# A change to a kernel

A Trainium2 kernel in raw Bass. Each change is traced through the code before it is run; then its result is given, and at the end why.

## The inputs

From the reference program:

~~~python
D_MODEL = 1024
BATCH = 1
SEQ = 256
DEPTH = 2
HEAD_DIM = 64
MIX_HEADS = D_MODEL // HEAD_DIM
A_HEADS = MIX_HEADS // 2
B_HEADS = MIX_HEADS - A_HEADS
C_HEADS = MIX_HEADS
C_KV_HEADS = max(1, C_HEADS // 8)
A_WIDTH = A_HEADS * HEAD_DIM
B_WIDTH = B_HEADS * HEAD_DIM
C_WIDTH = C_HEADS * HEAD_DIM
C_KV_WIDTH = C_KV_HEADS * HEAD_DIM
EVEN_IN = 4 * A_WIDTH + 4 * B_WIDTH
ODD_IN = 2 * C_WIDTH + 2 * C_KV_WIDTH
DILATED_PAIRS = ((128, 1), (512, 4), (2048, 16))
MOBA_BLOCK = 256
MOBA_TOPK = 3
MOBA_QCHUNK = 32
C_WINDOW = 128
BAND_BLOCK = 128
ROPE_THETA = 10000.0
NORM_EPS = 1e-6
NEG_INF = -1e30
N_EVEN = (DEPTH + 1) // 2
N_ODD = DEPTH // 2
kernel_name = "hybrid_dilated_moba_swa_sink_trunk"
_drawn_inputs = setup_inputs
def setup_inputs(seed: int = 0) -> dict:
    key = jax.random.key(seed)
    ks = jax.random.split(key, 16)
    def normal(k, shape, scale):
        return jax.random.normal(k, shape, jnp.float32) * scale
    def gain(k, shape):
        return 1.0 + 0.05 * jax.random.normal(k, shape, jnp.float32)
    return {
        'x': normal(ks[0], (BATCH, SEQ, D_MODEL), 1.0),
        'norm_even': gain(ks[1], (N_EVEN, D_MODEL)),
        'w_in_even': normal(ks[2], (N_EVEN, D_MODEL, EVEN_IN), D_MODEL ** -0.5),
        'w_out_even': normal(ks[3], (N_EVEN, A_WIDTH + B_WIDTH, D_MODEL), (A_WIDTH + B_WIDTH) ** -0.5),
        'qnorm_a': gain(ks[4], (N_EVEN, HEAD_DIM)),
        'knorm_a': gain(ks[5], (N_EVEN, HEAD_DIM)),
        'qnorm_b': gain(ks[6], (N_EVEN, HEAD_DIM)),
        'knorm_b': gain(ks[7], (N_EVEN, HEAD_DIM)),
        'norm_odd': gain(ks[8], (N_ODD, D_MODEL)),
        'w_in_odd': normal(ks[9], (N_ODD, D_MODEL, ODD_IN), D_MODEL ** -0.5),
        'w_out_odd': normal(ks[10], (N_ODD, C_WIDTH, D_MODEL), C_WIDTH ** -0.5),
        'qnorm_c': gain(ks[11], (N_ODD, HEAD_DIM)),
        'knorm_c': gain(ks[12], (N_ODD, HEAD_DIM)),
        'sinks_c': normal(ks[13], (N_ODD, C_HEADS), 1.0),
    }
def setup_inputs(seed=0):
    import zlib
    import numpy as np
    out = dict(_drawn_inputs(seed))
    spreads = {}
    factors = {'norm_even': 4.13,
     'qnorm_a': 8.0,
     'knorm_a': 8.0,
     'qnorm_b': 8.0,
     'knorm_b': 8.0,
     'norm_odd': 5.367,
     'qnorm_c': 8.0,
     'knorm_c': 8.0,
     'sinks_c': 20.188}
    for name, (base, spread) in spreads.items():
        noise = np.random.default_rng([zlib.crc32(name.encode()), seed]).standard_normal(out[name].shape)
        drawn = base * np.exp(spread * noise) if base else spread * noise
        out[name] = __import__('jax').numpy.asarray(drawn.astype(out[name].dtype))
    for name, factor in factors.items():
        out[name] = (out[name] * factor).astype(out[name].dtype)
    return out
~~~

## The kernel

This version passes the check below. Parts that the changes do not touch are left out, as marked.

~~~python
from contextlib import ExitStack
import numpy as np
import concourse.bass as bass
from concourse import mybir
F32 = mybir.dt.float32
F32R = mybir.dt.float32r
ALU = mybir.AluOpType
ACT = mybir.ActivationFunctionType
AX_X = mybir.AxisListType.X
P = 128
S = 256
T = S // P
D = 1024
K = D // P
HD = 64
HA = 8
HC = 16
NCOL = 512
CH = NCOL // HD
VW = HD + 1
EPS = 1e-6
NEG = -1e30
BIG = 3e38
ROPE_THETA = 10000.0
WINDOW = 128
CHUNKS = ([(n, NCOL) for n in ("qA", "kA", "vA", "qB", "kB", "vB", "zA", "zB", "o0", "o1")]
          + [("kvC", 256)] + [(n, NCOL) for n in ("qC0", "qC1", "zC0", "zC1", "p0", "p1")])
CHUNK = {n: i for i, (n, _) in enumerate(CHUNKS)}
PIECE = 1024
KPP = [PIECE // w for _, w in CHUNKS]
PIECES = [K // kpp for kpp in KPP]
FIRST_PIECE = [sum(PIECES[:i]) for i in range(len(CHUNKS))]
N_PIECES = sum(PIECES)
PER_DMA = 2
N_DMAS = N_PIECES // PER_DMA
RAW = 3
RING = 9
UNITS = [(c, t) for c in ("qA", "kA", "vA", "qB", "kB", "vB", "zA", "zB") for t in range(T)]
# ... lines 39 to 42 left out
UNIT = {u: i for i, u in enumerate(UNITS)}
def is_out(u):
    return UNITS[u][0][0] in "op"
QK = [u for u, (c, _) in enumerate(UNITS) if c[0] in "qk"]
ZU = [u for u, (c, _) in enumerate(UNITS) if c[0] == "z"]
VU = [u for u, (c, _) in enumerate(UNITS) if c[0] == "v"]
STAGED = [u for u in range(len(UNITS)) if u in QK or u in ZU]
PROJ = [u for u in range(len(UNITS)) if not is_out(u)]
OUTS = [u for u in range(len(UNITS)) if is_out(u)]
PARTS = {"q": 2, "k": 2, "v": 2, "z": 2, "o": 2, "p": 2, "kvC": 1, "qC0": 2, "qC1": 4, "zC0": 4, "zC1": 4}
SLOTS = []
for _u, (_c, _t) in enumerate(UNITS):
    _n = PARTS[_c] if _c in PARTS else PARTS[_c[0]]
    if _c in ("o0", "p0") and _t == 0:
        SLOTS += [(_u + j, i, _n) for i in range(_n) for j in range(2)]
    elif not (_c in ("o1", "p1") and _t == 0):
        SLOTS += [(_u, i, _n) for i in range(_n)]
N_SLOTS = len(SLOTS)
BEGIN = {u: min(n for n, s in enumerate(SLOTS) if s[0] == u) for u in range(len(UNITS))}
END = {u: max(n for n, s in enumerate(SLOTS) if s[0] == u) for u in range(len(UNITS))}
def end(chunk, t):
    return END[UNIT[chunk, t]]
STEPS = [("A", h) for h in range(HA)] + [("B", h) for h in range(HA)] + [("C", h) for h in range(HC)]
N_STEPS = len(STEPS)
SCORE_SLOTS = [end("kA", 1) + d for d in (4, 5, 7, 8, 10, 11, 13, 14)]
SCORE_SLOTS += [end("kB", 1) + 4 + d for d in range(HA)]
SCORE_SLOTS += [end("qC0", 1) + 6 + d for d in range(HC)]
TURN_SLOTS = [n + (2 if STEPS[s][0] == "C" else 1) for s, n in enumerate(SCORE_SLOTS)]
STEP_AT = {n: s for s, n in enumerate(SCORE_SLOTS)}
PROBS_AT = {n: s for s, n in enumerate(TURN_SLOTS)}
VALUE_AT = {n + 1: s for s, n in enumerate(TURN_SLOTS)}
assert len(STEP_AT) == len(PROBS_AT) == N_STEPS
PROBS = 3
TURN_AT = {}
for _i, _u in enumerate(QK):
    TURN_AT.setdefault(END[_u] + (5 if UNITS[_u] == ("qC0", 1) else 3), []).append(_i)
BATCHES = [(phase, t, half) for phase in range(4) for t in range(T) for half in range(2)]
BATCH = {b: i for i, b in enumerate(BATCHES)}
BATCH_AT = {0: [(0, 0, 0), (0, 0, 1)], 1: [(0, 1, 0), (0, 1, 1)],
            end("zB", 0) + 1: [(1, 0, 0)],
            end("zB", 1) + 3: [(1, 0, 1)], end("zB", 1) + 4: [(1, 1, 0), (1, 1, 1)],
            BEGIN[UNIT["o1", 1]]: [(2, 0, 0), (2, 0, 1)],
# ... lines 85 to 87 left out
BATCH_AT = {n: [BATCH[b] for b in bs] for n, bs in BATCH_AT.items()}
GATE_AT = {BEGIN[UNIT["zB", 0]]: [(0, 0, 0)], BEGIN[UNIT["zB", 0]] + 1: [(0, 1, 0)],
# ... lines 90 to 92 left out
GATES = [g for n in sorted(GATE_AT) for g in GATE_AT[n]]
JOBS = []
for _n in range(N_SLOTS):
# ... lines 96 to 98 left out
JOB = {j: i for i, j in enumerate(JOBS)}
def last_use(piece):
    c = max(i for i in range(len(CHUNKS)) if FIRST_PIECE[i] <= piece)
    return max(UNIT[CHUNKS[c][0], t] for t in range(T))
def split_slots():
    out = {-1: list(range(5))}
    p = 5
    for n in range(N_SLOTS):
        out[n] = []
        while p < N_PIECES and (p < RING or END[last_use(p - RING)] < n):
            c = max(i for i in range(len(CHUNKS)) if FIRST_PIECE[i] <= p)
            use = min(BEGIN[UNIT[CHUNKS[c][0], t]] for t in range(T))
            if len(out[n]) >= (1 if use > n + 2 else 2):
                break
            out[n].append(p)
            p += 1
    assert p == N_PIECES
    return out
SPLIT_AT = split_slots()
def bass_hybrid_dilated_moba_swa_sink_trunk(nc, x_d, w_d, gains_d, heads_d, cos_d, sin_d, masks_d, sinks_d, out_d):
    with ExitStack() as ctx:
        def sb(name, shape, dt=F32):
            return ctx.enter_context(nc.sbuf_tensor(name, shape, dt))
        def pb(name):
            return ctx.enter_context(nc.psum_tensor(name, [P, 512], F32))
        def sem(name):
            return ctx.enter_context(nc.semaphore(name))
        x_sb = sb("x_sb", [P, T, D])
        gains = sb("gains", [P, D])
        head_g = sb("head_g", [P, 2, 6, HD])
        cos_sb = sb("cos_sb", [P, T, HD])
        sin_sb = sb("sin_sb", [P, T, HD])
# ... lines 131 to 134 left out
        sinks = sb("sinks", [P, HC])
        neg_sinks = sb("neg_sinks", [P, HC])
        ident = sb("ident", [P, P])
        minus_half = sb("minus_half", [P, CH])
        raw = sb("raw", [P, RAW, PER_DMA, PIECE])
        w_hi = sb("w_hi", [P, RING, PIECE], F32R)
        w_lo = sb("w_lo", [P, RING, PIECE], F32R)
        a_hi = sb("a_hi", [P, K, S], F32R)
        a_lo = sb("a_lo", [P, K, S], F32R)
        act_src = sb("act_src", [P, T, D])
# ... lines 145 to 169 left out
        sc = [pb(f"sc{i}") for i in range(2)]
        tp = [pb(f"tp{i}") for i in range(2)]
        ob = [pb(f"ob{i}") for i in range(2)]
        x_in = [sem(f"x_in{t}") for t in range(T)]
        gain_in = [sem(f"gain_in{i}") for i in range(2)]
        gain_done = sem("gain_done")
        heads_in = sem("heads_in")
        tables_in = sem("tables_in")
        masks_in = sem("masks_in")
        first_in = sem("first_in")
        raw_in = [sem(f"raw_in{i}") for i in range(RAW)]
        hi_done = sem("hi_done")
        lo_done = sem("lo_done")
        const_done = sem("const_done")
        gp_chain = sem("gp_chain")
        dve_chain = sem("dve_chain")
        sumsq_done = sem("sumsq_done")
        rstd_done = sem("rstd_done")
        normed = sem("normed")
        turned = sem("turned")
        a_hi_done = sem("a_hi_done")
        a_lo_done = sem("a_lo_done")
        proj_done = sem("proj_done")
        out_added = sem("out_added")
# ... lines 194 to 209 left out
        sink_done = sem("sink_done")
        gated = sem("gated")
        stored = sem("stored")
        y_flat = y[:].rearrange("p t h d -> p (t h d)")
        block = ctx.enter_context(nc.Block())
        def parts_of(name):
            c = CHUNK[name]
            return CHUNKS[c][1], KPP[c], FIRST_PIECE[c]
        def probs_in_sbuf(eng, s):
            if s < HA:
                eng.wait_ge(probs_counted, s + 1)
            else:
                eng.wait_ge(probs_copied, s - HA + 1)
        def bank_free(eng, j):
            if j >= 2:
                kind, i = JOBS[j - 2]
                if kind == "turn":
                    eng.wait_ge(qk_ready, i + 1)
                elif kind == "probs":
                    probs_in_sbuf(eng, i)
                else:
                    eng.wait_ge(a_lo_done, i + 1)
        def query_scale(mixer, h, t):
            col = {"A": 0, "B": 2, "C": 4 + 2 * (h // CH)}[mixer] + t
            return r_qry[:, col, h % CH:h % CH + 1]
        def q_of(mixer, h):
            side = HD * (h % 2)
            return qk_t[side:side + HD, {"A": 0, "B": 8, "C": 0}[mixer] + h // 2, :]
# ... lines 238 to 246 left out
        SCORES_NEED = {"A": QK.index(UNIT["kA", 1]), "B": QK.index(UNIT["kB", 1]),
                       "C0": QK.index(UNIT["qC0", 1]), "C1": QK.index(UNIT["qC1", 1])}
        @block.sync
        def _(sp):
            sp.dma_start(y_flat[0:1, 0:D], gains_d[:, 0:D]).then_inc(gain_in[0], 16)
            sp.dma_start(x_sb[:, 0, :], x_d[0:P, :]).then_inc(x_in[0], 16)
            sp.dma_start(raw[:, 0, 0, :], w_d[0, :, 0:PIECE]).then_inc(first_in, 16)
            sp.dma_start(x_sb[:, 1, :], x_d[P:S, :]).then_inc(x_in[1], 16)
            sp.dma_start(raw[:, 0, 1, :], w_d[0, :, PIECE:2 * PIECE]).then_inc(raw_in[0], 16)
            for d in range(1, N_DMAS):
                if d >= RAW:
                    sp.wait_ge(lo_done, PER_DMA * (d - RAW + 1))
                sp.dma_start(raw[:, d % RAW, :, :].rearrange("p a n -> p (a n)"),
                             w_d[d, :, :]).then_inc(raw_in[d % RAW], 16)
                if d == 1:
                    sp.dma_start(y_flat[0:1, D:D + 12 * HD], heads_d).then_inc(heads_in, 16)
                    sp.dma_start(cos_sb[:], cos_d.rearrange("(t p) n -> p t n", p=P)).then_inc(tables_in, 16)
                    sp.dma_start(sin_sb[:], sin_d.rearrange("(t p) n -> p t n", p=P)).then_inc(tables_in, 16)
                if d == 3:
                    sp.dma_start(masks[:], masks_d[:, 0:6 * P].rearrange("p (m n) -> p m n", m=3)
                                 ).then_inc(masks_in, 16)
                    sp.dma_start(count_t[:], masks_d[:, 6 * P:9 * P]).then_inc(masks_in, 16)
                    sp.dma_start(sinks[:], sinks_d.to_broadcast([P, HC])).then_inc(masks_in, 16)
                if d == 4:
                    sp.wait_ge(normed, 4)
                    sp.dma_start(gains[:], gains_d[:, D:2 * D].to_broadcast([P, D])).then_inc(gain_in[1], 16)
            for i, u in enumerate(OUTS[4:]):
                name, t = UNITS[u]
                c = int(name[1]) * NCOL
                sp.wait_ge(out_added, 4 + i + 1)
                sp.dma_start(out_d[t * P:(t + 1) * P, c:c + NCOL], x_sb[:, t, c:c + NCOL]).then_inc(stored, 16)
            sp.wait_ge(stored, 16 * 4)
        @block.gpsimd
        def _(pool):
            steps = [0]
            def chain(ins):
                steps[0] += 1
                ins.then_inc(gp_chain, 1)
                pool.wait_ge(gp_chain, steps[0])
            chain(nc.gpsimd.memset(minus_half[:], -0.5))
            chain(nc.gpsimd.memset(ident[:], 0.0))
            pool.wait_ge(gain_in[0], 16)
            nc.gpsimd.partition_broadcast(gains[:], y_flat[0:1, 0:D], P).then_inc(gain_done, 1)
            nc.gpsimd.affine_select(out=ident[:], in_=ident[:], compare_op=ALU.not_equal, fill=1.0, base=0,
                                    pattern=[[-1, P]], channel_multiplier=1).then_inc(const_done, 1)
            for v in (va, vb, vc):
                nc.gpsimd.memset(v[:, :, :, HD:VW], 2.0).then_inc(const_done, 1)
            def row_norm(i):
                pool.wait_ge(sumsq_done, 2 * (i + 1))
                chain(nc.gpsimd.tensor_tensor(ms[:, i:i + 1], ssq[:, i, 0:1], ssq[:, i, 1:2], ALU.add))
                chain(nc.gpsimd.tensor_scalar(ms[:, i:i + 1], ms[:, i:i + 1], 1.0 / D, EPS, ALU.mult, ALU.add))
                chain(nc.gpsimd.tensor_tensor(rstd[:, i:i + 1], ms[:, i:i + 1], minus_half[:, 0:1], ALU.pow))
                nc.gpsimd.tensor_scalar(half_rstd[:, i:i + 1], rstd[:, i:i + 1], 0.5, None,
                                        ALU.mult).then_inc(rstd_done, 1)
            def head_norm(i):
                u = QK[i]
                name, t = UNITS[u]
                n = 2 if name == "kvC" else CH
                pool.wait_ge(msq_done, i + 1)
                if i >= 2:
                    pool.wait_ge(rotated, i - 1)
                    pool.wait_ge(qk_rstd, i - 1)
                chain(nc.gpsimd.tensor_scalar(r_tmp[:, i % 2, 0:n], msq[:, i % 2, 0:n], 1.0 / HD, EPS,
                                              ALU.mult, ALU.add))
                if name[0] == "k":
                    nc.gpsimd.tensor_tensor(r_key[:, i % 2, 0:n], r_tmp[:, i % 2, 0:n], minus_half[:, 0:n],
                                            ALU.pow).then_inc(qk_rstd, 1)
                else:
                    col = {"qA": 0, "qB": 2, "qC0": 4, "qC1": 6}[name] + t
                    chain(nc.gpsimd.tensor_tensor(r_qry[:, col, :], r_tmp[:, i % 2, :], minus_half[:], ALU.pow))
                    nc.gpsimd.tensor_scalar(r_qry[:, col, :], r_qry[:, col, :], -float(HD) ** -0.5, None,
                                            ALU.mult).then_inc(qk_rstd, 1)
            row_norm(0)
            row_norm(1)
            pool.wait_ge(heads_in, 16)
            chain(nc.gpsimd.partition_broadcast(head_g[:].rearrange("p a b n -> p (a b n)"),
                                                y_flat[0:1, D:D + 12 * HD], P))
            pool.wait_ge(tables_in, 32)
            for t in range(T):
                for dst, src, g in ((rope_c, cos_sb, 0), (rope_s, sin_sb, 1)):
                    nc.gpsimd.tensor_tensor(dst[:, t, :, :], head_g[:, g, :, :],
                                            src[:, t:t + 1, :].to_broadcast([P, 6, HD]),
                                            ALU.mult).then_inc(const_done, 1)
            qk_end = {}
            for i, u in enumerate(QK):
                qk_end.setdefault(END[u] + 1, []).append(i)
            for n in range(N_SLOTS):
                for i in qk_end.get(n, []):
                    head_norm(i)
                for t in range(T):
                    if n == END[UNIT["o1", t]] + 1:
                        row_norm(2 + t)
        @block.scalar
        def _(act):
            def sum_squares(i, half):
                t = i % 2
                if half == 0 and i < 2:
                    act.wait_ge(x_in[t], 16)
                n = 2 * i + half
                if n >= 1:
                    act.wait_ge(sumsq_done, n)
                if i >= 2:
                    act.wait_ge(head_copied, HC)
                nc.scalar.activation(ob[0][:], x_sb[:, t, half * NCOL:(half + 1) * NCOL], ACT.Square,
                                     accum_out=ssq[:, i, half:half + 1]).then_inc(sumsq_done, 1)
            def split_hi(p):
                d = p // PER_DMA
                if p == 0:
                    act.wait_ge(first_in, 16)
                else:
                    act.wait_ge(raw_in[d % RAW], 16 * (d // RAW + 1))
                if p >= RING:
                    act.wait_ge(proj_done, last_use(p - RING) + 1)
                nc.scalar.activation(w_hi[:, p % RING, :], raw[:, d % RAW, p % PER_DMA, :],
                                     ACT.Copy).then_inc(hi_done, 1)
            def batch_hi(b):
                phase, t, half = BATCHES[b]
                act.wait_ge(turned, b + 1)
                if phase > 0:
                    before = {1: UNIT["zB", t], 2: UNIT["o1", t], 3: UNIT["zC1", t]}[phase]
                    act.wait_ge(proj_done, before + 1)
                nc.scalar.activation(a_hi[:, 4 * half:4 * half + 4, t * P:(t + 1) * P],
                                     tp[JOB["batch", b] % 2][:].rearrange("p (k n) -> p k n", k=4),
                                     ACT.Copy).then_inc(a_hi_done, 1)
            def read_unit(u):
                name, t = UNITS[u]
                act.wait_ge(proj_done, u + 1)
                bank = acc[u % 2]
                row = 2 * int(u > UNIT["o1", 1]) + t
                act.wait_ge(rstd_done, row + 1)
                scale, half_scale = rstd[:, row:row + 1], half_rstd[:, row:row + 1]
                if u in STAGED:
                    e = STAGED.index(u)
                    if e >= 2:
                        former = STAGED[e - 2]
                        if former in QK:
                            act.wait_ge(rotated, QK.index(former) + 1)
                        else:
                            act.wait_ge(silu_done, ZU.index(former) + 1)
                    width = 2 * HD if name == "kvC" else NCOL
                    nc.scalar.activation(stage[:, e % 2, 0:width], bank[:, 0:width], ACT.Copy, scale=scale)
                    if name == "kvC":
                        nc.scalar.activation(vc[:, t, :, 0:HD],
                                             bank[:, width:2 * width].rearrange("p (h d) -> p h d", h=2),
                                             ACT.Copy, scale=scale).then_inc(v_ready, 1)
                    fn, scale = (ACT.Tanh, half_scale) if name[0] == "z" else (ACT.Square, scale)
                    nc.scalar.activation(stage2[:, e % 2, 0:width], bank[:, 0:width], fn,
                                         scale=scale).then_inc(staged, 1)
                else:
                    v = va if name == "vA" else vb
                    nc.scalar.activation(v[:, t, :, 0:HD], bank[:].rearrange("p (h d) -> p h d", h=HA),
                                         ACT.Copy, scale=scale).then_inc(v_ready, 1)
            def copy_turned(i):
                name, t = UNITS[QK[i]]
                act.wait_ge(qk_turned, i + 1)
                cols = slice(t * P, (t + 1) * P)
                bank = tp[JOB["turn", i] % 2]
                if name == "kvC":
                    nc.scalar.activation(kc_t[:, cols], bank[:, 0:P], ACT.Copy).then_inc(qk_ready, 1)
                else:
                    at = {"qA": 0, "kA": 4, "qB": 8, "kB": 12, "qC0": 0, "qC1": 4}[name]
                    if name[1] == "C":
                        act.wait_ge(scores_done, HA)
                    nc.scalar.activation(qk_t[:, at:at + 4, cols], bank[:].rearrange("p (k n) -> p k n", k=4),
                                         ACT.Copy).then_inc(qk_ready, 1)
# ... lines 412 to 421 left out
            def copy_probs(s):
                act.wait_ge(probs_turned, s + 1)
                if s >= 2:
                    act.wait_ge(head_done, s - 1)
                nc.scalar.activation(probs_t[:, s % 2, :], tp[JOB["probs", s] % 2][:, 0:3 * P],
                                     ACT.Copy).then_inc(probs_copied, 1)
            assert SPLIT_AT[-1] == [0, 1, 2, 3, 4]
            batch_hi(0)
            batch_hi(1)
            split_hi(0)
            split_hi(1)
            batch_hi(2)
            batch_hi(3)
            split_hi(2)
            for t in range(T):
                sum_squares(t, 0)
                sum_squares(t, 1)
            split_hi(3)
            split_hi(4)
            for n in range(N_SLOTS):
                for i in TURN_AT.get(n, []):
                    copy_turned(i)
                if n in PROBS_AT and PROBS_AT[n] >= HA:
                    copy_probs(PROBS_AT[n])
                for b in BATCH_AT.get(n, []):
                    if b >= 4:
                        batch_hi(b)
                for u in range(len(UNITS)):
                    if n == END[u] + 1 and not is_out(u):
                        read_unit(u)
                if n in STEP_AT:
# ... lines 453 to 461 left out
        def _(pe):
            def project(n):
# ... lines 464 to 468 left out
                if part == 0:
                    if u >= 2:
# ... lines 471 to 474 left out
                        else:
                            pe.wait_ge(v_ready, VU.index(u - 2) + 1)
                for k in range(K * part // parts, K * (part + 1) // parts):
                    p = first + k // kpp
                    if k % 4 == 0:
                        pe.wait_ge(a_lo_done, BATCH[phase, t, k // 4] + 1)
                    if k % kpp == 0 or k == K * part // parts:
                        pe.wait_ge(lo_done, p + 1)
                    cols = slice((k % kpp) * width, (k % kpp + 1) * width)
                    hi, lo = w_hi[:, p % RING, cols], w_lo[:, p % RING, cols]
# ... lines 485 to 526 left out
                last.then_inc(qk_turned, 1)
            def turn_batch(b):
                phase, t, half = BATCHES[b]
                if phase in (0, 2):
                    pe.wait_ge(normed, 2 * phase + 2 * t + half + 1)
                else:
                    pe.wait_ge(gated, GATES.index((phase // 2, t, half)) + 1)
                bank_free(pe, JOB["batch", b])
                for j in range(4):
                    c = half * NCOL + j * P
                    last = nc.tensor.transpose(tp[JOB["batch", b] % 2][:, j * P:(j + 1) * P],
                                               act_src[:, t, c:c + P], ident[:])
                last.then_inc(turned, 1)
            pe.wait_ge(const_done, 4)
            for n in range(N_SLOTS):
                for i in TURN_AT.get(n, []):
# ... lines 543 to 553 left out
        def _(dve):
            steps = [0]
            def chain(ins):
                steps[0] += 1
                ins.then_inc(dve_chain, 1)
                dve.wait_ge(dve_chain, steps[0])
            def split_lo(p):
                dve.wait_ge(hi_done, p + 1)
                nc.vector.tensor_tensor(w_lo[:, p % RING, :], raw[:, p // PER_DMA % RAW, p % PER_DMA, :],
                                        w_hi[:, p % RING, :].bitcast(F32), ALU.subtract).then_inc(lo_done, 1)
            def apply_gain(layer, t, half):
                cols = slice(half * NCOL, (half + 1) * NCOL)
                if layer == 0:
                    dve.wait_ge(gain_done, 1)
                    dve.wait_ge(x_in[t], 16)
                else:
                    dve.wait_ge(gain_in[1], 16)
                    dve.wait_ge(out_added, 2 * t + half + 1)
                    dve.wait_ge(turned, BATCH[1, t, 1] + 1)
                nc.vector.tensor_tensor(act_src[:, t, cols], x_sb[:, t, cols], gains[:, cols],
                                        ALU.mult).then_inc(normed, 1)
            def batch_lo(b):
                _, t, half = BATCHES[b]
                dve.wait_ge(a_hi_done, b + 1)
                cols = slice(t * P, (t + 1) * P)
                nc.vector.tensor_tensor(a_lo[:, 4 * half:4 * half + 4, cols],
                                        tp[JOB["batch", b] % 2][:].rearrange("p (k n) -> p k n", k=4),
                                        a_hi[:, 4 * half:4 * half + 4, cols].bitcast(F32),
                                        ALU.subtract).then_inc(a_lo_done, 1)
            def rotate(u):
                name, t = UNITS[u]
                i, e = QK.index(u), STAGED.index(u)
# ... lines 586 to 589 left out
                if i >= 2:
                    dve.wait_ge(qk_rstd, i - 1)
                    dve.wait_ge(qk_turned, i - 1)
                if i == 0:
                    dve.wait_ge(const_done, 8)
                nc.vector.tensor_reduce(msq[:, i % 2, 0:n],
                                        stage2[:, e % 2, 0:w].rearrange("p (h d) -> p h d", h=n),
                                        AX_X, ALU.add).then_inc(msq_done, 1)
# ... lines 598 to 617 left out
            def silu(u):
                name, t = UNITS[u]
                e, half = STAGED.index(u), ["zA", "zB", "zC0", "zC1"].index(name) % 2
                dve.wait_ge(staged, e + 1)
                dve.wait_ge(turned, BATCH[0 if name in ("zA", "zB") else 2, t, 1] + 1)
                nc.vector.scalar_tensor_tensor(out=act_src[:, t, half * NCOL:(half + 1) * NCOL],
                                               in0=stage2[:, e % 2, :], scalar=1.0, in1=stage[:, e % 2, :],
                                               op0=ALU.add, op1=ALU.mult).then_inc(silu_done, 1)
            def gate(layer, t, half):
                heads = slice(half * CH, (half + 1) * CH)
                dve.wait_ge(head_copied, HC * layer + CH * (half + 1))
                dve.wait_ge(silu_done, ZU.index(UNIT[[["zA", "zB"], ["zC0", "zC1"]][layer][half], t]) + 1)
                g = act_src[:, t, half * NCOL:(half + 1) * NCOL].rearrange("p (h d) -> p h d", h=CH)
                nc.vector.tensor_tensor(g, g, y[:, t, heads, 0:HD], ALU.mult).then_inc(gated, 1)
            def mask(s):
                mixer, h = STEPS[s]
                c = s if s < HC else s - HC
                m = masks[:, "ABC".index(mixer), :]
                need = mixer if mixer != "C" else f"C{h // CH}"
                dve.wait_ge(scores_done, s + 1)
                dve.wait_ge(qk_rstd, SCORES_NEED[need] + 1)
                if s >= PROBS:
                    dve.wait_ge(probs_turned, s - PROBS + 1)
                first = BIG if mixer != "C" else neg_sinks[:, h:h + 1]
                for t, cols, mk in ((0, slice(0, P), m[:, P:2 * P]), (1, slice(P, 3 * P), m)):
                    last = nc.vector.tensor_tensor_reduce(out=probs[:, s % PROBS, cols], in0=sc[s % 2][:, cols], in1=mk,
                                                          scale=query_scale(mixer, h, t), scalar=first,
                                                          op0=ALU.add, op1=ALU.min, accum_out=neg_m[:, c, t:t + 1])
                last.then_inc(masked, 1)
# ... lines 647 to 653 left out
            def copy_head(s):
                c = s if s < HC else s - HC
                o = ob[s % 2][:, 0:2 * VW].rearrange("p (t d) -> p t d", t=T)
                dve.wait_ge(head_done, s + 1)
                if s == 0:
                    dve.wait_ge(const_done, 8)
                if s >= HC:
                    dve.wait_ge(gated, 4)
                    dve.wait_ge(sink_done, c + 1)
# ... lines 663 to 670 left out
            def add_residual(u):
                name, t = UNITS[u]
                c = int(name[1]) * NCOL
                dve.wait_ge(proj_done, u + 1)
                if name[0] == "p":
                    dve.wait_ge(normed, 8)
                nc.vector.tensor_tensor(x_sb[:, t, c:c + NCOL], x_sb[:, t, c:c + NCOL], acc[u % 2][:],
                                        ALU.add).then_inc(out_added, 1)
            apply_gain(0, 0, 0)
            apply_gain(0, 0, 1)
            batch_lo(0)
            batch_lo(1)
            split_lo(0)
            apply_gain(0, 1, 0)
            split_lo(1)
            apply_gain(0, 1, 1)
            batch_lo(2)
            batch_lo(3)
            for p in (2, 3, 4):
                split_lo(p)
            dve.wait_ge(masks_in, 48)
            chain(nc.vector.tensor_scalar(neg_sinks[:], sinks[:], -1.0, None, ALU.mult))
            for n in range(N_SLOTS):
                if n in STEP_AT:
                    mask(STEP_AT[n])
# ... lines 696 to 700 left out
                    if not (n == END[UNIT["zC1", 1]] + 1 and t == 1):
                        gate(layer, t, half)
                for b in BATCH_AT.get(n, []):
                    if b >= 4:
                        batch_lo(b)
                for u in range(len(UNITS)):
                    if n == END[u] + 1:
# ... lines 708 to 710 left out
                            silu(u)
                        elif is_out(u):
                            add_residual(u)
                            if UNITS[u][0][0] == "o":
                                apply_gain(1, UNITS[u][1], int(UNITS[u][0][1]))
                if n == END[UNIT["zC1", 1]] + 1:
                    gate(1, 1, 1)
                for p in SPLIT_AT[n]:
# ... lines 719 to 724 left out
    cols = (heads[:, None] * HD + np.arange(HD)[None, :]).reshape(-1)
# ... lines 726 to 733 left out
        half = slice(i * NCOL, (i + 1) * NCOL)
# ... lines 735 to 751 left out
    return (np.concatenate([cos, cos], axis=1).astype(np.float32),
            np.concatenate([-sin, sin], axis=1).astype(np.float32), np.ascontiguousarray(m))
def kernel(**inputs):
# ... lines 755 to 761 left out
    arrays = {
        "x": a["x"][0],
        "w": w,
        "gains": np.concatenate([a["norm_even"][0], a["norm_odd"][0]])[None, :],
        "heads": np.concatenate(g + swapped)[None, :],
        "cos": cos,
        "sin": sin,
# ... lines 769 to 773 left out
    args = [nc.dram_tensor(f"in_{k}", v.shape, mybir.dt.from_np(v.dtype), kind="ExternalInput").ap()
            for k, v in arrays.items()]
    out = nc.dram_tensor("out", (S, D), F32, kind="ExternalOutput").ap()
# ... lines 777 to 780 left out
~~~

## The check

Each version is built for the chip and then run in the instruction-level simulator with its race detector on. The run must end, and the outputs must be finite and agree with the reference within bounds. A version can fail by a data race, a semaphore race, a deadlock, NaN or inf, wrong values, a read of memory that it has not written, or a refusal by the build. The simulator fills memory that was never written with NaN and refuses most reads of bytes that still belong to an earlier tile.

## Change 1, to the kernel above

~~~diff
--- before.py
+++ after.py
@@ -47,9 +47,8 @@
 ZU = [u for u, (c, _) in enumerate(UNITS) if c[0] == "z"]
 VU = [u for u, (c, _) in enumerate(UNITS) if c[0] == "v"]
 STAGED = [u for u in range(len(UNITS)) if u in QK or u in ZU]
-PROJ = [u for u in range(len(UNITS)) if not is_out(u)]
 OUTS = [u for u in range(len(UNITS)) if is_out(u)]
-PARTS = {"q": 2, "k": 2, "v": 2, "z": 2, "o": 2, "p": 2, "kvC": 1, "qC0": 2, "qC1": 4, "zC0": 4, "zC1": 4}
+PARTS = {"qA": 4, "q": 2, "k": 2, "v": 2, "z": 2, "o": 2, "p": 2, "kvC": 1, "qC0": 2, "qC1": 4, "zC0": 4, "zC1": 4}
 SLOTS = []
 for _u, (_c, _t) in enumerate(UNITS):
     _n = PARTS[_c] if _c in PARTS else PARTS[_c[0]]
@@ -75,10 +74,11 @@
 PROBS = 3
 TURN_AT = {}
 for _i, _u in enumerate(QK):
-    TURN_AT.setdefault(END[_u] + (5 if UNITS[_u] == ("qC0", 1) else 3), []).append(_i)
+    _n = END[_u] + 5 if UNITS[_u] == ("qC0", 1) else BEGIN[_u + 2] if _u < UNIT["qB", 0] else END[_u] + 3
+    TURN_AT.setdefault(_n, []).append(_i)
 BATCHES = [(phase, t, half) for phase in range(4) for t in range(T) for half in range(2)]
 BATCH = {b: i for i, b in enumerate(BATCHES)}
-BATCH_AT = {0: [(0, 0, 0), (0, 0, 1)], 1: [(0, 1, 0), (0, 1, 1)],
+BATCH_AT = {0: [(0, 0, 0), (0, 0, 1)], 3: [(0, 1, 0), (0, 1, 1)],
             end("zB", 0) + 1: [(1, 0, 0)],
             end("zB", 1) + 3: [(1, 0, 1)], end("zB", 1) + 4: [(1, 1, 0), (1, 1, 1)],
             BEGIN[UNIT["o1", 1]]: [(2, 0, 0), (2, 0, 1)],
@@ -100,12 +100,13 @@
 def last_use(piece):
     c = max(i for i in range(len(CHUNKS)) if FIRST_PIECE[i] <= piece)
     return max(UNIT[CHUNKS[c][0], t] for t in range(T))
+BATCH1_AT = 3
 def split_slots():
-    out = {-1: list(range(5))}
-    p = 5
+    out = {-1: list(range(4))}
+    p = 4
     for n in range(N_SLOTS):
         out[n] = []
-        while p < N_PIECES and (p < RING or END[last_use(p - RING)] < n):
+        while n > BATCH1_AT and p < N_PIECES and (p < RING or END[last_use(p - RING)] < n):
             c = max(i for i in range(len(CHUNKS)) if FIRST_PIECE[i] <= p)
             use = min(BEGIN[UNIT[CHUNKS[c][0], t]] for t in range(T))
             if len(out[n]) >= (1 if use > n + 2 else 2):
@@ -124,7 +125,8 @@
         def sem(name):
             return ctx.enter_context(nc.semaphore(name))
         x_sb = sb("x_sb", [P, T, D])
-        gains = sb("gains", [P, D])
+        gains = sb("gains", [P, 2, K])
+        head_row = sb("head_row", [1, 12 * HD])
         head_g = sb("head_g", [P, 2, 6, HD])
         cos_sb = sb("cos_sb", [P, T, HD])
         sin_sb = sb("sin_sb", [P, T, HD])
@@ -170,13 +172,12 @@
         sc = [pb(f"sc{i}") for i in range(2)]
         tp = [pb(f"tp{i}") for i in range(2)]
         ob = [pb(f"ob{i}") for i in range(2)]
-        x_in = [sem(f"x_in{t}") for t in range(T)]
-        gain_in = [sem(f"gain_in{i}") for i in range(2)]
-        gain_done = sem("gain_done")
+        x_in = [sem(f"x_in{i}") for i in range(2 * T)]
+        gain_in = sem("gain_in")
         heads_in = sem("heads_in")
         tables_in = sem("tables_in")
         masks_in = sem("masks_in")
-        first_in = sem("first_in")
+        early_in = [sem(f"early_in{i}") for i in range(2)]
         raw_in = [sem(f"raw_in{i}") for i in range(RAW)]
         hi_done = sem("hi_done")
         lo_done = sem("lo_done")
@@ -185,7 +186,6 @@
         dve_chain = sem("dve_chain")
         sumsq_done = sem("sumsq_done")
         rstd_done = sem("rstd_done")
-        normed = sem("normed")
         turned = sem("turned")
         a_hi_done = sem("a_hi_done")
         a_lo_done = sem("a_lo_done")
@@ -210,7 +210,6 @@
         sink_done = sem("sink_done")
         gated = sem("gated")
         stored = sem("stored")
-        y_flat = y[:].rearrange("p t h d -> p (t h d)")
         block = ctx.enter_context(nc.Block())
         def parts_of(name):
             c = CHUNK[name]
@@ -228,7 +227,7 @@
                 elif kind == "probs":
                     probs_in_sbuf(eng, i)
                 else:
-                    eng.wait_ge(a_lo_done, i + 1)
+                    eng.wait_ge(a_lo_done, 4 * (i + 1))
         def query_scale(mixer, h, t):
             col = {"A": 0, "B": 2, "C": 4 + 2 * (h // CH)}[mixer] + t
             return r_qry[:, col, h % CH:h % CH + 1]
@@ -248,28 +247,27 @@
                        "C0": QK.index(UNIT["qC0", 1]), "C1": QK.index(UNIT["qC1", 1])}
         @block.sync
         def _(sp):
-            sp.dma_start(y_flat[0:1, 0:D], gains_d[:, 0:D]).then_inc(gain_in[0], 16)
-            sp.dma_start(x_sb[:, 0, :], x_d[0:P, :]).then_inc(x_in[0], 16)
-            sp.dma_start(raw[:, 0, 0, :], w_d[0, :, 0:PIECE]).then_inc(first_in, 16)
-            sp.dma_start(x_sb[:, 1, :], x_d[P:S, :]).then_inc(x_in[1], 16)
-            sp.dma_start(raw[:, 0, 1, :], w_d[0, :, PIECE:2 * PIECE]).then_inc(raw_in[0], 16)
-            for d in range(1, N_DMAS):
+            sp.dma_start(x_sb[:, 0, 0:NCOL], x_d[0:P, 0:NCOL]).then_inc(x_in[0], 16)
+            sp.dma_start(x_sb[:, 0, NCOL:D], x_d[0:P, NCOL:D]).then_inc(x_in[1], 16)
+            sp.dma_start(gains[:], gains_d.rearrange("p (l k) -> p l k", l=2)).then_inc(gain_in, 16)
+            for d in range(2):
+                sp.dma_start(raw[:, d, 0, :], w_d[d, :, 0:PIECE]).then_inc(early_in[d], 16)
+                sp.dma_start(raw[:, d, 1, :], w_d[d, :, PIECE:2 * PIECE]).then_inc(raw_in[d], 16)
+            sp.dma_start(head_row[:], heads_d).then_inc(heads_in, 16)
+            sp.dma_start(x_sb[:, 1, 0:NCOL], x_d[P:S, 0:NCOL]).then_inc(x_in[2], 16)
+            sp.dma_start(x_sb[:, 1, NCOL:D], x_d[P:S, NCOL:D]).then_inc(x_in[3], 16)
+            sp.dma_start(cos_sb[:], cos_d.rearrange("(t p) n -> p t n", p=P)).then_inc(tables_in, 16)
+            sp.dma_start(sin_sb[:], sin_d.rearrange("(t p) n -> p t n", p=P)).then_inc(tables_in, 16)
+            for d in range(2, N_DMAS):
                 if d >= RAW:
                     sp.wait_ge(lo_done, PER_DMA * (d - RAW + 1))
                 sp.dma_start(raw[:, d % RAW, :, :].rearrange("p a n -> p (a n)"),
                              w_d[d, :, :]).then_inc(raw_in[d % RAW], 16)
-                if d == 1:
-                    sp.dma_start(y_flat[0:1, D:D + 12 * HD], heads_d).then_inc(heads_in, 16)
-                    sp.dma_start(cos_sb[:], cos_d.rearrange("(t p) n -> p t n", p=P)).then_inc(tables_in, 16)
-                    sp.dma_start(sin_sb[:], sin_d.rearrange("(t p) n -> p t n", p=P)).then_inc(tables_in, 16)
-                if d == 3:
+                if d == 4:
                     sp.dma_start(masks[:], masks_d[:, 0:6 * P].rearrange("p (m n) -> p m n", m=3)
                                  ).then_inc(masks_in, 16)
                     sp.dma_start(count_t[:], masks_d[:, 6 * P:9 * P]).then_inc(masks_in, 16)
                     sp.dma_start(sinks[:], sinks_d.to_broadcast([P, HC])).then_inc(masks_in, 16)
-                if d == 4:
-                    sp.wait_ge(normed, 4)
-                    sp.dma_start(gains[:], gains_d[:, D:2 * D].to_broadcast([P, D])).then_inc(gain_in[1], 16)
             for i, u in enumerate(OUTS[4:]):
                 name, t = UNITS[u]
                 c = int(name[1]) * NCOL
@@ -285,8 +283,6 @@
                 pool.wait_ge(gp_chain, steps[0])
             chain(nc.gpsimd.memset(minus_half[:], -0.5))
             chain(nc.gpsimd.memset(ident[:], 0.0))
-            pool.wait_ge(gain_in[0], 16)
-            nc.gpsimd.partition_broadcast(gains[:], y_flat[0:1, 0:D], P).then_inc(gain_done, 1)
             nc.gpsimd.affine_select(out=ident[:], in_=ident[:], compare_op=ALU.not_equal, fill=1.0, base=0,
                                     pattern=[[-1, P]], channel_multiplier=1).then_inc(const_done, 1)
             for v in (va, vb, vc):
@@ -316,17 +312,19 @@
                     chain(nc.gpsimd.tensor_tensor(r_qry[:, col, :], r_tmp[:, i % 2, :], minus_half[:], ALU.pow))
                     nc.gpsimd.tensor_scalar(r_qry[:, col, :], r_qry[:, col, :], -float(HD) ** -0.5, None,
                                             ALU.mult).then_inc(qk_rstd, 1)
+            pool.wait_ge(heads_in, 16)
+            chain(nc.gpsimd.partition_broadcast(head_g[:].rearrange("p a b n -> p (a b n)"), head_row[:], P))
             row_norm(0)
-            row_norm(1)
-            pool.wait_ge(heads_in, 16)
-            chain(nc.gpsimd.partition_broadcast(head_g[:].rearrange("p a b n -> p (a b n)"),
-                                                y_flat[0:1, D:D + 12 * HD], P))
             pool.wait_ge(tables_in, 32)
             for t in range(T):
                 for dst, src, g in ((rope_c, cos_sb, 0), (rope_s, sin_sb, 1)):
                     nc.gpsimd.tensor_tensor(dst[:, t, :, :], head_g[:, g, :, :],
                                             src[:, t:t + 1, :].to_broadcast([P, 6, HD]),
                                             ALU.mult).then_inc(const_done, 1)
+                if t == 0:
+                    row_norm(1)
+            pool.wait_ge(masks_in, 48)
+            nc.gpsimd.tensor_scalar(neg_sinks[:], sinks[:], -1.0, None, ALU.mult).then_inc(const_done, 1)
             qk_end = {}
             for i, u in enumerate(QK):
                 qk_end.setdefault(END[u] + 1, []).append(i)
@@ -340,8 +338,8 @@
         def _(act):
             def sum_squares(i, half):
                 t = i % 2
-                if half == 0 and i < 2:
-                    act.wait_ge(x_in[t], 16)
+                if i < 2:
+                    act.wait_ge(x_in[2 * t + half], 16)
                 n = 2 * i + half
                 if n >= 1:
                     act.wait_ge(sumsq_done, n)
@@ -351,8 +349,8 @@
                                      accum_out=ssq[:, i, half:half + 1]).then_inc(sumsq_done, 1)
             def split_hi(p):
                 d = p // PER_DMA
-                if p == 0:
-                    act.wait_ge(first_in, 16)
+                if p in (0, 2):
+                    act.wait_ge(early_in[d], 16)
                 else:
                     act.wait_ge(raw_in[d % RAW], 16 * (d // RAW + 1))
                 if p >= RING:
@@ -365,9 +363,18 @@
                 if phase > 0:
                     before = {1: UNIT["zB", t], 2: UNIT["o1", t], 3: UNIT["zC1", t]}[phase]
                     act.wait_ge(proj_done, before + 1)
-                nc.scalar.activation(a_hi[:, 4 * half:4 * half + 4, t * P:(t + 1) * P],
-                                     tp[JOB["batch", b] % 2][:].rearrange("p (k n) -> p k n", k=4),
-                                     ACT.Copy).then_inc(a_hi_done, 1)
+                bank, cols = tp[JOB["batch", b] % 2], slice(t * P, (t + 1) * P)
+                if phase in (0, 2):
+                    if b == 0:
+                        act.wait_ge(gain_in, 16)
+                    for j in range(4):
+                        k = 4 * half + j
+                        nc.scalar.activation(a_hi[:, k, cols], bank[:, j * P:(j + 1) * P], ACT.Copy,
+                                             scale=gains[:, phase // 2, k:k + 1]).then_inc(a_hi_done, 1)
+                else:
+                    nc.scalar.activation(a_hi[:, 4 * half:4 * half + 4, cols],
+                                         bank[:].rearrange("p (k n) -> p k n", k=4),
+                                         ACT.Copy).then_inc(a_hi_done, 4)
             def read_unit(u):
                 name, t = UNITS[u]
                 act.wait_ge(proj_done, u + 1)
@@ -425,27 +432,26 @@
                     act.wait_ge(head_done, s - 1)
                 nc.scalar.activation(probs_t[:, s % 2, :], tp[JOB["probs", s] % 2][:, 0:3 * P],
                                      ACT.Copy).then_inc(probs_copied, 1)
-            assert SPLIT_AT[-1] == [0, 1, 2, 3, 4]
+            assert SPLIT_AT[-1] == [0, 1, 2, 3]
             batch_hi(0)
             batch_hi(1)
             split_hi(0)
             split_hi(1)
-            batch_hi(2)
-            batch_hi(3)
+            sum_squares(0, 0)
+            sum_squares(0, 1)
             split_hi(2)
-            for t in range(T):
-                sum_squares(t, 0)
-                sum_squares(t, 1)
             split_hi(3)
-            split_hi(4)
             for n in range(N_SLOTS):
                 for i in TURN_AT.get(n, []):
                     copy_turned(i)
                 if n in PROBS_AT and PROBS_AT[n] >= HA:
                     copy_probs(PROBS_AT[n])
                 for b in BATCH_AT.get(n, []):
-                    if b >= 4:
+                    if b >= 2:
                         batch_hi(b)
+                if n == BATCH1_AT:
+                    sum_squares(1, 0)
+                    sum_squares(1, 1)
                 for u in range(len(UNITS)):
                     if n == END[u] + 1 and not is_out(u):
                         read_unit(u)
@@ -476,8 +482,8 @@
                             pe.wait_ge(v_ready, VU.index(u - 2) + 1)
                 for k in range(K * part // parts, K * (part + 1) // parts):
                     p = first + k // kpp
-                    if k % 4 == 0:
-                        pe.wait_ge(a_lo_done, BATCH[phase, t, k // 4] + 1)
+                    if k % 4 == 0 or phase in (0, 2):
+                        pe.wait_ge(a_lo_done, 4 * BATCH[phase, t, k // 4] + (k % 4 + 1 if phase in (0, 2) else 4))
                     if k % kpp == 0 or k == K * part // parts:
                         pe.wait_ge(lo_done, p + 1)
                     cols = slice((k % kpp) * width, (k % kpp + 1) * width)
@@ -527,15 +533,18 @@
                 last.then_inc(qk_turned, 1)
             def turn_batch(b):
                 phase, t, half = BATCHES[b]
-                if phase in (0, 2):
-                    pe.wait_ge(normed, 2 * phase + 2 * t + half + 1)
+                src = x_sb if phase in (0, 2) else act_src
+                if phase == 0:
+                    pe.wait_ge(x_in[2 * t + half], 16)
+                elif phase == 2:
+                    pe.wait_ge(out_added, 2 * t + half + 1)
                 else:
                     pe.wait_ge(gated, GATES.index((phase // 2, t, half)) + 1)
                 bank_free(pe, JOB["batch", b])
                 for j in range(4):
                     c = half * NCOL + j * P
                     last = nc.tensor.transpose(tp[JOB["batch", b] % 2][:, j * P:(j + 1) * P],
-                                               act_src[:, t, c:c + P], ident[:])
+                                               src[:, t, c:c + P], ident[:])
                 last.then_inc(turned, 1)
             pe.wait_ge(const_done, 4)
             for n in range(N_SLOTS):
@@ -561,25 +570,24 @@
                 dve.wait_ge(hi_done, p + 1)
                 nc.vector.tensor_tensor(w_lo[:, p % RING, :], raw[:, p // PER_DMA % RAW, p % PER_DMA, :],
                                         w_hi[:, p % RING, :].bitcast(F32), ALU.subtract).then_inc(lo_done, 1)
-            def apply_gain(layer, t, half):
-                cols = slice(half * NCOL, (half + 1) * NCOL)
-                if layer == 0:
-                    dve.wait_ge(gain_done, 1)
-                    dve.wait_ge(x_in[t], 16)
-                else:
-                    dve.wait_ge(gain_in[1], 16)
-                    dve.wait_ge(out_added, 2 * t + half + 1)
-                    dve.wait_ge(turned, BATCH[1, t, 1] + 1)
-                nc.vector.tensor_tensor(act_src[:, t, cols], x_sb[:, t, cols], gains[:, cols],
-                                        ALU.mult).then_inc(normed, 1)
             def batch_lo(b):
-                _, t, half = BATCHES[b]
-                dve.wait_ge(a_hi_done, b + 1)
-                cols = slice(t * P, (t + 1) * P)
-                nc.vector.tensor_tensor(a_lo[:, 4 * half:4 * half + 4, cols],
-                                        tp[JOB["batch", b] % 2][:].rearrange("p (k n) -> p k n", k=4),
-                                        a_hi[:, 4 * half:4 * half + 4, cols].bitcast(F32),
-                                        ALU.subtract).then_inc(a_lo_done, 1)
+                phase, t, half = BATCHES[b]
+                bank, cols = tp[JOB["batch", b] % 2], slice(t * P, (t + 1) * P)
+                if phase in (0, 2):
+                    if b == 0:
+                        dve.wait_ge(gain_in, 16)
+                    for j in range(4):
+                        k = 4 * half + j
+                        dve.wait_ge(a_hi_done, 4 * b + j + 1)
+                        nc.vector.scalar_tensor_tensor(out=a_lo[:, k, cols], in0=bank[:, j * P:(j + 1) * P],
+                                                       scalar=gains[:, phase // 2, k:k + 1],
+                                                       in1=a_hi[:, k, cols].bitcast(F32),
+                                                       op0=ALU.mult, op1=ALU.subtract).then_inc(a_lo_done, 1)
+                else:
+                    dve.wait_ge(a_hi_done, 4 * (b + 1))
+                    ks = slice(4 * half, 4 * half + 4)
+                    nc.vector.tensor_tensor(a_lo[:, ks, cols], bank[:].rearrange("p (k n) -> p k n", k=4),
+                                            a_hi[:, ks, cols].bitcast(F32), ALU.subtract).then_inc(a_lo_done, 4)
             def rotate(u):
                 name, t = UNITS[u]
                 i, e = QK.index(u), STAGED.index(u)
@@ -590,8 +598,8 @@
                 if i >= 2:
                     dve.wait_ge(qk_rstd, i - 1)
                     dve.wait_ge(qk_turned, i - 1)
-                if i == 0:
-                    dve.wait_ge(const_done, 8)
+                if i < 2:
+                    dve.wait_ge(const_done, 6 + 2 * i)
                 nc.vector.tensor_reduce(msq[:, i % 2, 0:n],
                                         stage2[:, e % 2, 0:w].rearrange("p (h d) -> p h d", h=n),
                                         AX_X, ALU.add).then_inc(msq_done, 1)
@@ -619,7 +627,8 @@
                 name, t = UNITS[u]
                 e, half = STAGED.index(u), ["zA", "zB", "zC0", "zC1"].index(name) % 2
                 dve.wait_ge(staged, e + 1)
-                dve.wait_ge(turned, BATCH[0 if name in ("zA", "zB") else 2, t, 1] + 1)
+                if name[1] == "C":
+                    dve.wait_ge(turned, BATCH[1, t, 1] + 1)
                 nc.vector.scalar_tensor_tensor(out=act_src[:, t, half * NCOL:(half + 1) * NCOL],
                                                in0=stage2[:, e % 2, :], scalar=1.0, in1=stage[:, e % 2, :],
                                                op0=ALU.add, op1=ALU.mult).then_inc(silu_done, 1)
@@ -636,6 +645,8 @@
                 need = mixer if mixer != "C" else f"C{h // CH}"
                 dve.wait_ge(scores_done, s + 1)
                 dve.wait_ge(qk_rstd, SCORES_NEED[need] + 1)
+                if s == HC:
+                    dve.wait_ge(const_done, 9)
                 if s >= PROBS:
                     dve.wait_ge(probs_turned, s - PROBS + 1)
                 first = BIG if mixer != "C" else neg_sinks[:, h:h + 1]
@@ -655,8 +666,6 @@
                 c = s if s < HC else s - HC
                 o = ob[s % 2][:, 0:2 * VW].rearrange("p (t d) -> p t d", t=T)
                 dve.wait_ge(head_done, s + 1)
-                if s == 0:
-                    dve.wait_ge(const_done, 8)
                 if s >= HC:
                     dve.wait_ge(gated, 4)
                     dve.wait_ge(sink_done, c + 1)
@@ -673,23 +682,14 @@
                 c = int(name[1]) * NCOL
                 dve.wait_ge(proj_done, u + 1)
                 if name[0] == "p":
-                    dve.wait_ge(normed, 8)
+                    dve.wait_ge(turned, BATCH[2, t, 1] + 1)
+                    dve.wait_ge(sumsq_done, 8)
                 nc.vector.tensor_tensor(x_sb[:, t, c:c + NCOL], x_sb[:, t, c:c + NCOL], acc[u % 2][:],
                                         ALU.add).then_inc(out_added, 1)
-            apply_gain(0, 0, 0)
-            apply_gain(0, 0, 1)
             batch_lo(0)
             batch_lo(1)
-            split_lo(0)
-            apply_gain(0, 1, 0)
-            split_lo(1)
-            apply_gain(0, 1, 1)
-            batch_lo(2)
-            batch_lo(3)
-            for p in (2, 3, 4):
+            for p in SPLIT_AT[-1]:
                 split_lo(p)
-            dve.wait_ge(masks_in, 48)
-            chain(nc.vector.tensor_scalar(neg_sinks[:], sinks[:], -1.0, None, ALU.mult))
             for n in range(N_SLOTS):
                 if n in STEP_AT:
                     mask(STEP_AT[n])
@@ -701,7 +701,7 @@
                     if not (n == END[UNIT["zC1", 1]] + 1 and t == 1):
                         gate(layer, t, half)
                 for b in BATCH_AT.get(n, []):
-                    if b >= 4:
+                    if b >= 2:
                         batch_lo(b)
                 for u in range(len(UNITS)):
                     if n == END[u] + 1:
@@ -711,8 +711,6 @@
                             silu(u)
                         elif is_out(u):
                             add_residual(u)
-                            if UNITS[u][0][0] == "o":
-                                apply_gain(1, UNITS[u][1], int(UNITS[u][0][1]))
                 if n == END[UNIT["zC1", 1]] + 1:
                     gate(1, 1, 1)
                 for p in SPLIT_AT[n]:
@@ -762,7 +760,7 @@
     arrays = {
         "x": a["x"][0],
         "w": w,
-        "gains": np.concatenate([a["norm_even"][0], a["norm_odd"][0]])[None, :],
+        "gains": np.concatenate([a[k][0].reshape(K, P).T for k in ("norm_even", "norm_odd")], axis=1),
         "heads": np.concatenate(g + swapped)[None, :],
         "cos": cos,
         "sin": sin,
~~~

### Trace

1. Hunks in order.
- PROJ goes. PARTS gains `"qA": 4`. TURN_AT uses `BEGIN[_u + 2]` for the first four QK units. Batches 2 and 3 move to slot 3.
- split_slots preloads 4 pieces and places none before slot 4.
- `gains` becomes [P,2,K], and `head_row` [1,768] is new.
- x_in becomes 4 semaphores and gain_in one. early_in is new. gain_done, first_in, normed and y_flat go.
- bank_free now counts a_lo_done by 4.
- sync: DMAs are reordered and masks move to d==4.
- Pool: the gains broadcast goes, row_norm(1) moves between the rope tables, and neg_sinks moves here.
- ACT: batch_hi scales by gain in four slices of `tp`, and sum_squares moves.
- PE: a_lo_done is waited per k, and transposes read x_sb in phases 0 and 2.
- DVE: apply_gain goes, batch_lo works per slice, and waits change in rotate, silu, mask, copy_head and add_residual.
- Host: gains layout.

2. Slots. qA,0 takes 0-3, qA,1 4-7, kA 8-11, vA 12-15, qB 16-19, kB 20-23. Scores start at end("kA",1)+4 = 15. Later slots are the old ones plus 4, so the uniqueness assert on STEP_AT and PROBS_AT keeps its outcome. TURN_AT for units 0..3 is 8, 10, 12, 14, and the next is qB,0 at 17+3 = 20. The last A turn (14) precedes score slot 15.

3. Pieces. qA is pieces 0-3, preloaded. n=4: p4; n=5: p5; n=6: use 8 > 8 is false, so p6 and p7; n=7: p8; n=8: p9 (END of qA,1 is 7 < 8). kA begins at 8 with pieces 4..7 split. n=10: p11, then p12 breaks because its use is 16; n=11: p12; n=12: p13, ring mate 4 with END 11; n=16: p17, mate 8 with END 15. A middle trip, n=22: p23, for vB at 24. No piece falls behind its use.

4. Weight DMAs. p0 waits early_in[0], p1 raw_in[0]≥16, p2 early_in[1], p3 raw_in[1]≥16, p4 raw_in[2]≥16, p6 raw_in[0]≥32. d=3 overwrites raw slot 0 after lo_done 2, and d=4 slot 1 after lo_done 4, which the preloaded splits supply. Each early semaphore has a single DMA, so no half-landed transfer can meet another's wait.

5. Could masks_in block Pool for ever? The masks DMAs follow lo_done≥4. DVE reaches 4 before its slot loop, needing only hi_done 4 and batches 0 and 1. ACT needs x_in[0..1], gain_in and raw data for those. Pool sits upstream only through const_done 4, issued before its wait. No cycle.

6. row_norm(1) waits sumsq_done 4, issued by ACT in slot 3 after batch_hi(3). That needs turned 4, from PE in slot 3. PE slots 0..3 need a_lo_done up to 8 and lo_done up to 4. DVE at slot 4 (rotate unit 0) needs const_done 6: 1+3+2, raised before row_norm(1). Rotate i=1 at slot 8 needs 8, reached after it. The value 6 covers t=0 tables for all six gain rows, which is what kA,0 needs too. copy_head's dropped wait of 8 is covered by rotate i=1 earlier on DVE.

7. Turns. Turn 0 on PE at slot 8 needs rotate 0 (DVE slot 4). Rotate i=2 at slot 10 waits qk_turned 1 (PE slot 8), and rotate i=3 at 12 waits 2 (PE slot 10). ACT read_unit(2) at 10 waits rotated 1. Each of these waits points to an earlier slot.

8. a_hi and a_lo counts. Batch b raises 4, either as four 1s or one 4. DVE waits 4b+j+1 or 4(b+1). PE at k=5, batch 1, waits 4+1+1 = 6. The last batch, 15, gives 64. `bank_free` for batch 2 waits a_lo_done 4, that is all DVE reads of batch 0, each following ACT's read of that slice. Is `.then_inc(a_lo_done, 4)` legal on a compute engine? The Trainium skill's overview lists increments of 1 for compute semaphores beside 16 for DMA, with no stated refusal of 4. Some risk remains.

9. Gain values. Transposing columns half*512+j*128 puts channel k*128+p on partition p, k = 4*half+j. Host: reshape(K,P).T[p,k] = g[128k+p], concatenated along axis 1, so `gains[:, phase // 2, k:k+1]` is right. ACT makes round(x·g) and DVE x·g minus that. The scalar_tensor_tensor has one PSUM tensor, one SBUF tensor and a [P,1] SBUF scalar, all starting at partition 0. The concatenated array may be column-major. How it reaches the simulator is in left-out lines; a copy by value is harmless.

10. Bank sharing. In batch 0, `dve.wait_ge(a_hi_done, 4 * b + j + 1)` frees DVE on slice 0 while ACT starts slice 1 of the same `tp` bank and quadrants. Both only read. The Trainium skill's PSUM page says even read against read in one bank × quadrant raises PSUM_COLLISION on silicon and can return wrong data. The old whole-bank wait excluded this. So the change is unsafe on the chip. The check runs in a simulator, and its race definition speaks of unordered accesses and bank conflicts. Two reads change no bytes, and nothing shown states whether such a pair is flagged. This stays open.

11. x_sb. Phase 0 transposes wait x_in[2t+half], and phase 2 ones wait out_added 2t+half+1, the count apply_gain used. "o" residuals write x_sb after proj_done, after PE's phase 0 transposes. ACT's squares end before rstd_done and read_unit, upstream of every head. "p" residuals wait turned for (2,t,1) and sumsq_done 8, covering both readers. ACT's layer-2 squares show no direct out_added wait. The calling lines are left out.

12. act_src. In layer 0 nothing reads it before silu, so dropping that wait is sound. Layer C silu waits turned for (1,t,1), the last transposes reading those rows; halves of t are turned in order.

13. DVE lost `masks_in, 48`. mask(0) reads `masks` after `qk_rstd` ≥ 4, raised by Pool head_norm, which is issued after Pool's wait on masks_in. neg_sinks: mask(16) waits const_done 9 = 8 + 1. Later ACT uses of sinks follow `masked`, so far as printed.

14. ob[0]: squares of row 1 now run at ACT slot 3. The first values write follows slot 15's scores and ACT's later work. `head_row` has its own DMA and wait heads_in 16, and its broadcast is chained before the tables read it across Pool cores. `y` is no longer used as staging, so its first writer is copy_head. SBUF shrinks: gains fell from 4096 to 64 bytes per partition against head_row's 3072.

15. Weighing. No deadlock, stale read or value error follows from the printed lines. The riskiest new access is the concurrent ACT and DVE reading of one `tp` bank. Its bytes are protected by a_hi_done per slice and bank_free, but its bank is not exclusive. If the detector counts read pairs, the failure would come at batch 0 as a bank conflict. Otherwise a pass is expected, and that is the more likely forecast.

Verdict before the run: it passes the check (chance of passing: 68 in 100).

### Result

The version failed with a data race.

~~~text
PsumBankConflict: PSUM bank conflict (core 0): DVE READ(tp0) and the earlier Activation READ(tp0) both use PSUM bank 4, partitions 0-31, and nothing orders them: the earlier instruction is Activation instruction #4 and engine DVE is only synchronized with Activation instructions through #1.
Prior Instruction I-294 : ACT Activation out=[dt.float32r@a_hi_set+768:[[2048, 128], [1, 128]]] in=[dt.float32@tp0_set+384:[[512, 128], [1, 128]], 0, dt.float32@gains_set+3:[[16, 128], [1, 1]], 0] func=ActivationFunctionType.Copy  update:S[a_hi_done]++1
Current Instruction I-2773 : DVE TensorScalarPtr wait:S[a_hi_done]>=1 out=[dt.float32r@a_lo_set:[[2048, 128], [1, 128]]] in=[dt.float32@tp0_set:[[512, 128], [1, 128]], dt.float32@gains_set:[[16, 128], [1, 1]], dt.float32@a_hi_set:[[2048, 128], [1, 128]]] op0=AluOpType.mult reverse0=False op1=AluOpType.subtract reverse1=False apply_transpose=False is_tensor_scalar_addr=False is_scalar_tensor_tensor=True is_tensor_tensor_scan=False negate_second_output=False  update:S[a_lo_done]++1
~~~

## Trying a fix

Step 10 names it: DVE I-2773 reads `tp0` on `a_hi_done`>=1, ordered only after Activation instruction #1, while instruction #4 (I-294, column 384) still reads bank 4. `batch_lo` must wait for all four slices, in phases 0 and 2.

~~~diff
--- before.py
+++ after.py
@@ -579,5 +579,5 @@
                     for j in range(4):
                         k = 4 * half + j
-                        dve.wait_ge(a_hi_done, 4 * b + j + 1)
+                        dve.wait_ge(a_hi_done, 4 * (b + 1))
                         nc.vector.scalar_tensor_tensor(out=a_lo[:, k, cols], in0=bank[:, j * P:(j + 1) * P],
                                                        scalar=gains[:, phase // 2, k:k + 1],
~~~

ACT raises `a_hi_done` to 4 * (b + 1) with its last read of the batch's bank, so no DVE read of that bank overlaps one by ACT. ACT's slices need nothing from DVE's half of the same batch, so the wait closes no cycle. `a_lo_done` keeps its four steps for PE, and the next writer still waits for them. What remains is a later fault in left-out lines, such as `x_sb` squares in layer 2; a pass is likely. Chance of passing: 85 in 100.

The patched version passed the check.

The run confirms that waiting for all four ACT slices removes the reported conflict and that no other fault appears in the check; nothing was run on a chip. The patch cures the fault. It gives up the overlap of DVE's slices with ACT's inside one batch, while PE keeps the per-slice `a_lo_done` counts. After j = 0 the repeated wait adds nothing. The `else` branch already waited for the whole batch.

## Why change 1 failed

The rule that decides is stated by the message and by the Trainium skill's PSUM page: two engines must be ordered per bank and quadrant, reads against reads included. Before the change each batch was one ACT activation, and `dve.wait_ge(a_hi_done, b + 1)` let DVE read the bank only after it.

On a chip the fault could also do harm: the same page records ScalarE-read with VectorE-read raising the error on every execute measured with overlapping streams, readers mostly getting wrong data. This kernel on a chip was not run.

The trace in hindsight. Step 10 found the pair, the bank and the lost whole-bank wait, then left it open: "Two reads change no bytes, and nothing shown states whether such a pair is flagged." Step 15 turned that into a forecast of a pass. It was assumed that the checker spares read pairs. Step 10 itself says that the race definition speaks of bank conflicts, and the PSUM page counts reads against reads as collisions. With `4 * b + j + 1` equal to 1 at the first trip and three more ACT reads of the bank unordered, a failure by bank conflict was the better forecast before the run.

Step 8 checked only that ACT's read of each slice precedes DVE's, by address and not by bank. Its worry about `.then_inc(a_lo_done, 4)` was unfounded for this check, since the patched version keeps it and passes.

Step 3's placements are right, but its listing skips n=9. END of unit qA,1 is 7, and p10 (mate 1) goes in at n=9 and p11 at n=10, as listed. Nothing hangs on the omission.

To carry over. When a wait that covered a whole PSUM bank is split into per-slice waits, check every pair of engines by bank and 32-partition quadrant, two reads included, not by column.
